# A change to a kernel

A Trainium2 kernel in Tile. Each change is traced through the code before it is run; then its result is given, and at the end why.

## The inputs

From the reference program:

~~~python
D_MODEL = 1024
BATCH = 1
SEQ = 1024
DEPTH = 1
DEC_BATCH = 1
DEC_SEQ = 32
PAST_LEN = 512
CHUNK = 64
N_HEADS = 16
HEAD_DIM = 64
ATTN_WIDTH = N_HEADS * HEAD_DIM
CONV_WIDTH = D_MODEL
CONV_K = 31
CONV_HIST = CONV_K - 1
Q_BLOCK = 128
EPS = 1e-6
OFF_Q = 0
OFF_K = OFF_Q + ATTN_WIDTH
OFF_V = OFF_K + ATTN_WIDTH
OFF_F = OFF_V + ATTN_WIDTH
OFF_GA = OFF_F + N_HEADS
OFF_UA = OFF_GA + ATTN_WIDTH
OFF_UB = OFF_UA + CONV_WIDTH
OFF_GB = OFF_UB + CONV_WIDTH
OFF_MA = OFF_GB + CONV_WIDTH
OFF_MB = OFF_MA + D_MODEL
IN_WIDTH = OFF_MB + D_MODEL
kernel_name = "fox_conformer_gated_hybrid_step"
_drawn_inputs = setup_inputs
def setup_inputs(seed: int = 0) -> dict:
    key = jax.random.key(seed)
    ks = jax.random.split(key, 20)
    nrm = lambda k, shape, scale: jax.random.normal(k, shape, jnp.float32) * scale
    return {
        "x_prompt": nrm(ks[0], (BATCH, SEQ, D_MODEL), 1.0),
        "x_sample": nrm(ks[1], (DEC_BATCH, DEC_SEQ, D_MODEL), 1.0),
        "cache_k": nrm(ks[2], (DEPTH, DEC_BATCH, PAST_LEN, N_HEADS, HEAD_DIM), 1.0),
        "cache_v": nrm(ks[3], (DEPTH, DEC_BATCH, PAST_LEN, N_HEADS, HEAD_DIM), 1.0),
        "cache_logf": jax.nn.log_sigmoid(nrm(ks[4], (DEPTH, DEC_BATCH, PAST_LEN, N_HEADS), 1.0) + 2.5),
        "state_conv": nrm(ks[5], (DEPTH, DEC_BATCH, CONV_HIST, CONV_WIDTH), 0.5),
        "norm_g": 1.0 + nrm(ks[6], (DEPTH, D_MODEL), 0.02),
        "w_in": nrm(ks[7], (DEPTH, D_MODEL, IN_WIDTH), D_MODEL ** -0.5),
        "b_f": jax.random.uniform(ks[8], (DEPTH, N_HEADS), jnp.float32, 1.0, 4.0),
        "q_g": 1.0 + nrm(ks[9], (DEPTH, HEAD_DIM), 0.02),
        "k_g": 1.0 + nrm(ks[10], (DEPTH, HEAD_DIM), 0.02),
        "w_dw": nrm(ks[11], (DEPTH, CONV_K, CONV_WIDTH), CONV_K ** -0.5),
        "b_dw": nrm(ks[12], (DEPTH, CONV_WIDTH), 0.02),
        "ln_g": 1.0 + nrm(ks[13], (DEPTH, CONV_WIDTH), 0.02),
        "ln_b": nrm(ks[14], (DEPTH, CONV_WIDTH), 0.02),
        "w_pa": nrm(ks[15], (DEPTH, ATTN_WIDTH, D_MODEL), ATTN_WIDTH ** -0.5),
        "w_pb": nrm(ks[16], (DEPTH, CONV_WIDTH, D_MODEL), CONV_WIDTH ** -0.5),
        "w_out": nrm(ks[17], (DEPTH, D_MODEL, D_MODEL), D_MODEL ** -0.5),
    }
def setup_inputs(seed=0):
    import zlib
    import numpy as np
    out = dict(_drawn_inputs(seed))
    spreads = {}
    factors = {'cache_logf': 6.42, 'q_g': 8.0, 'b_dw': 7.667, 'ln_g': 8.0, 'ln_b': 8.0}
    for name, (base, spread) in spreads.items():
        noise = np.random.default_rng([zlib.crc32(name.encode()), seed]).standard_normal(out[name].shape)
        drawn = base * np.exp(spread * noise) if base else spread * noise
        out[name] = __import__('jax').numpy.asarray(drawn.astype(out[name].dtype))
    for name, factor in factors.items():
        out[name] = (out[name] * factor).astype(out[name].dtype)
    return out
~~~

## The kernel

This version passes the check below. Parts that the changes do not touch are left out, as marked.

~~~python
from contextlib import ExitStack
import numpy as np
import concourse.bass as bass
import concourse.tile as tile
from concourse import mybir
F32 = mybir.dt.float32
F32R = mybir.dt.float32r
BF16 = mybir.dt.bfloat16
AF = mybir.ActivationFunctionType
ALU = mybir.AluOpType
AX = mybir.AxisListType
D = 1024
T = 1024
TS = 32
TT = T + TS
PAST = 512
H = 16
HD = 64
KT = 8
# ... lines 20 to 25 left out
R_U, R_V, R_T, R_S = 0.3, 0.25, 0.3, 0.15
HB = 264
HT = 2 * HB
# ... lines 29 to 32 left out
VC = 260
GROUPS = ("ua", "ub", "ga", "ma", "k", "q", "gb", "mb")
OUTW = ("pb", "pa", "out")
WIDX = {(g, f): i * 8 + f for i, g in enumerate(GROUPS + OUTW) for f in range(8)}
# ... lines 37 to 42 left out
def build(tc, xT, xt, wv, wf, ckT, cv, clT, stT, vec, cst, yT, kT, vO, lfO, cpT, csT):
# ... lines 44 to 46 left out
    def pool(name, bufs=1, stack=es, **kw):
# ... lines 48 to 56 left out
    s_g = {g: dram.tile([8, 128, TT], F32, name=f"s_{g}") for g in ("ma", "mb", "ga", "gb")}
# ... lines 58 to 67 left out
    def f32(ap):
        return ap.bitcast(F32)
    def load_raw(key, offset=2000):
        with tc.high_priority(offset=offset):
            rawp.append(rawp.pop(0))
            raw = rawp[-1].tile([128, KT, 128], F32, name="raw", tag="raw", bufs=1)
            nc.sync.dma_start(raw, wf[WIDX[key]])
        return raw
    def split_w(raw, offset=2000):
        with tc.high_priority(offset=offset):
            wh = wps[0].tile([128, KT, 128], F32R, name="wh", tag="wh")
            nc.scalar.copy(wh, raw)
            wl = wps[0].tile([128, KT, 128], F32R, name="wl", tag="wl")
            for k0, k1 in WSP:
                nc.gpsimd.tensor_sub(wl[:, k0:k1, :], raw[:, k0:k1, :], f32(wh[:, k0:k1, :]))
        return wh, wl
    def mms(ps, w, rh, rl, sl, kts=range(KT), first=True, last=True):
        wh, wl = w
        n, N = 0, 3 * len(kts)
        for kt in kts:
            for a, b in ((wh, rh), (wl, rh), (wh, rl)):
                nc.tensor.matmul(ps, a[:, kt, :], b(kt, sl), start=(first and n == 0), stop=(last and n == N - 1))
# ... lines 90 to 93 left out
    chores = []
    pace = {"tick": 0, "n": 0, "rate": 0.0, "credit": 0.0}
    def later(n, fn):
        pace["n"] += 1
        late.append((pace["tick"] + n, pace["n"], fn))
        late.sort(key=lambda e: e[:2])
    def beat():
        pace["tick"] += 1
        while late and late[0][0] <= pace["tick"]:
            late.pop(0)[2]()
        if taps or chores:
            pace["credit"] += pace["rate"]
        while pace["credit"] >= 0 and (taps or chores):
            if chores:
                cost, fn = chores.pop(0)
                fn()
            else:
                cost = taps.pop(0)() or 1.0
            pace["credit"] -= cost
# ... lines 113 to 138 left out
    xh = xp.tile([128, KT, TT], F32R, name="xh", tag="h")
    xl = xp.tile([128, KT, TT], F32R, name="xl", tag="l")
    X = lambda kt, sl: xh[:, kt, sl]
    XL = lambda kt, sl: xl[:, kt, sl]
# ... lines 143 to 147 left out
        def tile(self, *a, **k):
            self.n += 1
            return (pq if self.n % 5 == 4 else pjA).tile(*a, **k)
# ... lines 151 to 154 left out
    cvp = pool("cvp", 2, stack=pcv, side="right")
    pwp = ExitStack()
    wps.append(pool("wp", 2, stack=pwp, side="right"))
    rawp.append(wps[0])
# ... lines 159 to 170 left out
        with tc.high_priority(offset=3000):
# ... lines 172 to 202 left out
    def conv_taps(f):
# ... lines 204 to 216 left out
        taps.extend(items[:4] + pend + items[4:])
# ... lines 218 to 234 left out
    def u_steps(f, pj):
# ... lines 236 to 245 left out
        for g, ev in (("ub", ev_ub), ("ua", ev_ua)):
# ... lines 247 to 265 left out
    with tc.high_priority(offset=9000):
# ... lines 267 to 269 left out
        nc.sync.dma_start(raws[0], wf[WIDX["ub", 0]])
        nc.sync.dma_start(vec_t, vec)
        nc.sync.dma_start(raws[1], wf[WIDX["ua", 0]])
# ... lines 273 to 300 left out
    half = slice(0, D // 2), slice(D // 2, D)
# ... lines 302 to 311 left out
    def root(t0, nt):
        rs = rs9[:, t0:t0 + nt]
# ... lines 314 to 318 left out
    def scale(t, h, pool=False):
        r = rows(t)
        x, f = xtok[t][:r, half[h]], rs9[:r, t:t + 1]
# ... lines 322 to 326 left out
    def x_split(c, ws, u, jobs):
# ... lines 328 to 342 left out
        for kt in range(KT):
# ... lines 344 to 348 left out
            nc.scalar.mul(xh[:, kt, sl], pt[:, :n], vcol(V_NG, kt))
            nc.vector.scalar_tensor_tensor(xl[:, kt, sl], pt[:, :n], vcol(V_NG, kt), f32(xh[:, kt, sl]),
# ... lines 351 to 353 left out
            behind.append(lambda kt=kt: project(kt))
# ... lines 355 to 363 left out
    def low(i, p, eng):
# ... lines 365 to 368 left out
    squares(1, sl=half[0])
    squares(1, False, half[1], part)
    nc.vector.tensor_add(rs9[:, 1:2], rs9[:, 1:2], part)
    step = root(0, 2)
# ... lines 373 to 379 left out
    low(0, 0, nc.vector)
    steps_of = {}
    def rooted(t0, nt):
        steps_of[t0] = root(t0, nt)
# ... lines 384 to 388 left out
    plan.extend([("ub", 1), ("ua", 1)] + [("v", c) for c in range(4)] + [("ub", 2), ("ua", 2)])
    V, G = nc.vector, nc.gpsimd
    x_split(0, ws0, u0, {
        0: [lambda: low(1, 0, V), lambda: high(0, 1), lambda: low(0, 1, G)],
        1: [lambda: high(1, 1), lambda: low(1, 1, V), lambda: high(0, 2), lambda: low(0, 2, G)],
        2: [lambda: high(1, 2), lambda: low(1, 2, G), lambda: squares(2)],
# ... lines 395 to 413 left out
    rawp.extend(pool(f"rx{i}", 1, stack=prw, side="right") for i in range(2))
# ... lines 415 to 420 left out
    nc.vector.tensor_add(xsm, f32(xh[:, :, T:]), f32(xl[:, :, T:]))
    def split_v(c):
        wh2, wl2, raws2 = [], [], []
        for hf in range(2):
            with tc.high_priority(offset=1500):
                raw = vp.tile([128, 4, VC], F32, name="vraw", tag="vraw", bufs=2)
                nc.sync.dma_start(raw, wv[c, :, hf * 4:hf * 4 + 4, :])
                wh = vp.tile([128, 4, VC], F32R, name="vwh", tag="vwh", bufs=4)
                nc.scalar.copy(wh, raw)
                wl = vp.tile([128, 4, VC], F32R, name="vwl", tag="vwl", bufs=4)
                for k in (0, 2):
                    nc.gpsimd.tensor_sub(wl[:, k:k + 2, :], raw[:, k:k + 2, :], f32(wh[:, k:k + 2, :]))
            wh2.append(wh)
            wl2.append(wl)
            raws2.append(raw)
        def running():
# ... lines 437 to 441 left out
            pace["credit"] -= 1.3
            later(4, lambda: gathered(ps))
# ... lines 444 to 448 left out
            nc.vector.tensor_reduce(vs, v4.rearrange("p j n -> p n j"), axis=AX.X, op=ALU.add)
            nc.vector.tensor_copy(z[:TS, 8, 4 * c:4 * c + 4], vs[:, 256:])
            nc.sync.dma_start(vO[T:, 256 * c:256 * c + 256], vs[:, :256])
            nc.sync.dma_start(s_vs[:, 256 * c:256 * c + 256], vs[:, :256])
        later(14, running)
        return wh2, wl2
    pace["rate"] = R_U
    u_proj(1, pj)
    for c in range(4):
        if c == 2:
            while ("done", 0) not in sides:
                pump(1)
            def shifted():
                shift_of(sides["y", 0])
                taps[:0] = sums(0)
            later(6, shifted)
        pace["rate"] = R_V
        wh2, wl2 = split.pop(("v", c))
        for t in range(8):
            ps = pj.tile([128, 512], F32, name="pjv", tag="pj")
            n = 0
            for kt in range(KT):
                sl = slice(t * 128, t * 128 + 128)
                wh, wl = wh2[kt // 4][:, kt % 4, :], wl2[kt // 4][:, kt % 4, :]
                for a, b in ((xh[:, kt, sl], wh), (xl[:, kt, sl], wh), (xh[:, kt, sl], wl)):
                    nc.tensor.matmul(ps[:, :VC], a, b, start=(n == 0), stop=(n == 23))
                    n += 1
                beat()
            if t == 2:
                fetch()
            vf = vp.tile([128, 256], F32, name="vf", tag="vf", bufs=6)
            nc.scalar.copy(vf, ps[:, :256])
            vb = vp.tile([128, 4, 128], F32R, name="vb", tag="vb", bufs=5)
            nc.scalar.copy(vb[:, :, 0:64], ps[:, :256].rearrange("p (h d) -> p h d", h=4))
            nc.scalar.copy(z[:, t, 4 * c:4 * c + 4], ps[:, 256:260])
            nc.sync.dma_start(vO[t * 128:t * 128 + 128, 256 * c:256 * c + 256], vf)
            def low(ps=ps, vb=vb, t=t, c=c):
                nc.vector.tensor_sub(vb[:, :, 64:128], ps[:, :256].rearrange("p (h d) -> p h d", h=4),
                                     f32(vb[:, :, 0:64]))
                nc.sync.dma_start(s_v[t, :, 4 * c:4 * c + 4, :], f32(vb))
            later(3, low)
    pvw.close()
    pst = ExitStack()
    pt = pool("pt", 1, stack=pst)
    pw = pool("pw", 1, stack=pst)
    ptm = ExitStack()
    tm = pool("tm", 1, stack=ptm, side="right")
    t2 = [pt.tile([128, 4, HT], F32R, name=f"t2{a}") for a in "hl"]
    t3 = [pt.tile([128, 4, HT], F32R, name=f"t3{a}") for a in "hl"]
    t1f = tm.tile([128, 4, HT], F32, name="t1f")
    LO, HI = slice(0, HT), slice(HT, TT)
    def parts(dst, j, t, eng=None):
        nc.scalar.copy(dst[0][:, j, :], t)
# ... lines 502 to 517 stand in the diff
        if e:
            pairs += [("ub", e, "ua", e)]
        if i == 5:
            pairs += [("gb", 4, "gb", 5)]
    pairs += [("gb", 6, "gb", 7)] + [("ga", f, "ga", f + 1) for f in range(0, 8, 2)]
    NP = len(pairs)
    BP = 56
    LEAD = 22
    W = {}
    S0 = [0]
    def at(t, fn):
        later(t - pace["tick"], fn)
    def raws_of(i):
        if i >= NP:
            return
        g, f, g2, f2 = pairs[i]
        with tc.high_priority(offset=2500):
            w = W[i] = {}
            for a, key in (("a", (g, f)), ("b", (g2, f2))):
                w[a] = pw.tile([128, KT, 128], F32, name="raw" + a, tag="raw" + a, bufs=2)
                nc.sync.dma_start(w[a], wf[WIDX[key]])
            w["a11"], w["a12"] = w["a"][:, 0:4, :], w["a"][:, 4:8, :]
            w["a21"], w["a22"] = w["b"][:, 0:4, :], w["b"][:, 4:8, :]
    def w_sum(i, dst, x, y, own=None):
        w = W[i]
        if own:
            w[dst] = pw.tile([128, 4, 128], F32, name=own, tag=own)
        else:
# ... lines 546 to 552 stand in the diff
            wl = pw.tile([128, 4, 128], F32R, name="swl", tag="swl", bufs=4)
            nc.gpsimd.tensor_sub(wl, raw, f32(wh))
        W[i][k] = wh, wl
    def prepare(i):
        if i >= NP:
            return
        s = S0[0] + i * BP
# ... lines 560 to 568 stand in the diff
    def x_block(k0, s):
        return tuple((lambda kt, c, a=a: a[:, k0 + kt, s.start + c * HB:s.start + c * HB + HB]) for a in (xh, xl))
    OPS = {"b11": x_block(0, LO), "t1": x_block(0, HI), "b21": x_block(4, LO), "b22": x_block(4, HI)}
    def t_op(name, t):
        OPS[name] = tuple((lambda kt, c, a=a: a[:, kt, c * HB:c * HB + HB]) for a in t)
    t_op("t2", t2)
    t_op("t3", t3)
    raws_of(0)
    raws_of(1)
    S0[0] = pace["tick"] + 6 * KT
    prepare(0)
    for j in range(4):
        chores.append((0.0, lambda j=j: t_build(j)))
    pace["rate"] = R_T
    u_proj(2, pj)
    assert pace["tick"] == S0[0]
    while chores:
        chores.pop(0)[1]()
    t1 = (xh[:, 0:4, HI], xl[:, 0:4, HI])
    for j in range(4):
        parts(t1, j, t1f[:, j, :])
    ptm.close()
    prw.close()
    pwp.close()
    pps.close()
    pt4 = pool("pt4", 1, stack=pst)
    ev = pool("ev", 1, stack=pst)
    psW = pool("psW", 1, stack=pst, space=PS)
    t4 = [pt4.tile([128, 4, HT], F32R, name=f"t4{a}") for a in "hl"]
    t_op("t4", t4)
    pfp = ExitStack()
    pkq = ExitStack()
# ... lines 601 to 607 stand in the diff
    def bank(tag="B"):
        return psW.tile([128, 2, 512], F32, name="ps" + tag, tag=tag)
    def two(ap):
        return ap.rearrange("p (c n) -> p c n", c=2)
    def tile_t():
        return ev.tile([128, HT], F32, name="t", tag="t", bufs=3)
    def mul_u(u, half, a, b):
        if half:
            nc.vector.tensor_mul(u[:, 30 + HT:30 + T], a[:, :T - HT], b[:, :T - HT])
            nc.vector.tensor_mul(u[:, 60 + T:60 + T + TS], a[:, T - HT:], b[:, T - HT:])
        else:
            nc.vector.tensor_mul(u[:, 30:30 + HT], a, b)
    class Gates:
        def __init__(self, s, g, f, g2, f2):
            self.rows = (g, f), (g2, f2)
            self.fn = AF.Silu if g[0] == "g" else None
        def block(self, r, half, put):
            t = tile_t()
            put(t)
            g, f = self.rows[r]
            if self.fn is not None:
                nc.scalar.activation(t, t, self.fn)
            nc.sync.dma_start(s_g[g][f, :, HI if half else LO], t)
        def c11(self, b):
            t = tile_t()
            if self.fn is None:
                nc.scalar.copy(two(t), b)
            else:
                nc.scalar.activation(two(t), b, self.fn)
            g, f = self.rows[0]
            nc.sync.dma_start(s_g[g][f, :, LO], t)
    class Inputs:
        def __init__(self, s, g, f, g2, f2):
            self.f = f
            self.kept = {}
        def block(self, r, half, put):
            if not half:
                self.u = u = u_tile(self.f)
                put(u[:, 30:30 + HT])
                nc.vector.tensor_mul(u[:, 30:30 + HT], u[:, 30:30 + HT], self.sig)
                return
            t = tile_t()
            put(t)
            if r:
                self.ua = t
                return
            nc.scalar.activation(t, t, AF.Sigmoid)
            def end():
                mul_u(self.u, 1, self.ua, t)
                u_done(self.f)
            later(3, end)
        def c11(self, b):
            self.sig = tile_t()
            nc.scalar.activation(two(self.sig), b, AF.Sigmoid)
    class Keys:
        def __init__(self, s, g, f, g2, f2):
            self.f, self.s = f, s
            self.n = {}
        def tile(self, r):
            if r not in self.n:
                self.n[r] = kqps[0].tile([128, TT], F32, name="qn", tag=f"qn{r}")
            return self.n[r]
        def block(self, r, half, put):
            sl = HI if half else LO
            put(self.tile(r)[:, sl])
            self.norm(r, half)
        def c11(self, b):
            nc.scalar.copy(two(self.tile(0)[:, LO]), b)
            self.norm(0, 0)
        def norm(self, r, half):
            f, qn = self.f, self.tile(r)
            gv, dst, smp = (qg8, s_q, qs_t) if r else (vec_t[:, V_KG:V_KG + 1], s_k, ks_t)
# ... lines 680 to 690 stand in the diff
                nc.vector.tensor_sub(s[0], s[2], f32(s[1]))
            def root():
                pm = bank()
                for c in range(2):
# ... lines 695 to 701 stand in the diff
                nc.vector.scalar_tensor_tensor(qn[:, sl], qn[:, sl], gv, s[2], op0=ALU.mult, op1=ALU.mult)
            def out():
                nc.scalar.copy(s[1][:, :n], qn[:, o:o + n])
                nc.gpsimd.tensor_sub(s[0][:, :n], qn[:, o:o + n], f32(s[1][:, :n]))
                nc.sync.dma_start(dst[0, f * 128:(f + 1) * 128, o:o + n], f32(s[1][:, :n]))
                nc.sync.dma_start(dst[1, f * 128:(f + 1) * 128, o:o + n], f32(s[0][:, :n]))
                if not r:
# ... lines 709 to 715 stand in the diff
        s = S0[0] + i * BP
        assert pace["tick"] == s
        prepare(i + 1)
        at(s + 34, lambda: raws_of(i + 2))
        p = KIND.get(pairs[i][0], Gates)(s, *pairs[i])
        ps = {}
        kept = {}
        def p1_out():
            kept["v"] = ev.tile([128, HT], F32, name="v", tag="v")
            nc.scalar.copy(two(kept["v"]), ps[0])
        def n2_out():
            kept["n"] = ev.tile([128, HT], F32, name="n", tag="n")
            nc.vector.tensor_sub(two(kept["n"]), ps[1], two(kept["v"]))
        def v3_out():
            nc.vector.tensor_add(two(kept["v"]), ps[2], two(kept["n"]))
        def c22(t):
            nc.vector.tensor_sub(two(t), two(kept["v"]), ps[3])
        def c21(t):
            nc.vector.tensor_add(two(t), ps[2], two(kept["n"]))
# ... lines 735 to 743 stand in the diff
                ps[b] = bank("ABCD"[b])[:, :, :HB]
            for c in range(2):
                for kt in range(4):
                    for n, (a, x) in enumerate(((wh, oh), (wl, oh), (wh, ol))):
                        nc.tensor.matmul(ps[b][:, c, :], a[:, kt, :], x(kt, c), start=(first and kt == 0 and n == 0),
                                         stop=(kt == 3 and n == 2), skip_group_check=not first)
                    beat()
        del W[i]
    NZ = 9 * H
    zf = z.rearrange("p a b -> p (a b)")
    def small(name):
        return fps[0].tile([128, NZ], F32, name=name, tag=name)
    def log_sigmoid():
        fps.append(pool("fp", 1, stack=pfp, side="right"))
        lf = fps[0].tile([128, 9, H], F32, name="lf")
        lff = lf.rearrange("p a b -> p (a b)")
        az, ee, s2, ac = small("az"), small("ee"), small("s2"), small("ac")
        V = nc.vector
        ops = [
            lambda: V.tensor_add(z, z, vec_t[:, V_BF:V_BF + H].unsqueeze(1).broadcast_to([128, 9, H])),
            lambda: (V.scalar_tensor_tensor(az, zf, -1.0, zf, op0=ALU.mult, op1=ALU.max),
                     nc.scalar.activation(ee, az, AF.Exp, scale=-1.0)),
            lambda: V.tensor_scalar(ac, ee, 2.0, None, op0=ALU.add),
            lambda: V.reciprocal(ac, ac),
            lambda: V.tensor_mul(ee, ee, ac),
            lambda: V.tensor_mul(s2, ee, ee),
            lambda: V.tensor_scalar(ac, s2, 1.0 / 17, None, op0=ALU.mult),
        ]
        for m in range(7, 0, -1):
            ops.append(lambda m=m: V.scalar_tensor_tensor(ac, ac, 1.0 / (2 * m + 1), s2, op0=ALU.add, op1=ALU.mult))
        ops += [
            lambda: V.scalar_tensor_tensor(ac, ac, 1.0, ee, op0=ALU.add, op1=ALU.mult),
            lambda: V.tensor_scalar(az, zf, 0.0, None, op0=ALU.min),
            lambda: (V.scalar_tensor_tensor(lff, ac, -2.0, az, op0=ALU.mult, op1=ALU.add),
                     nc.sync.dma_start(lfO, lff)),
        ]
        chores.extend([(0.3, op) for op in ops])
        sides["lf"] = lf
    def forget_sums():
        lf = sides["lf"]
        lfT = fps[0].tile([H, TT], F32, name="lfT")
        def turned(c):
            pt = bank()[:, 0, :]
            for t in range(4 * c, min(4 * c + 4, 9)):
                r = 128 if t < 8 else TS
                nc.tensor.transpose(pt[:H, (t % 4) * 128:(t % 4) * 128 + r], lf[:r, t, :], ident[:r, :r])
            w = min(512, TT - c * 512)
            nc.vector.tensor_copy(lfT[:, c * 512:c * 512 + w], pt[:H, :w])
            if c == 2:
                forget_rows(lfT)
        for c in range(3):
            later(8 * c, lambda c=c: turned(c))
    def forget_rows(lfT):
# ... lines 797 to 814 left out
        def out():
# ... lines 816 to 819 left out
            for i, rw in enumerate((ch, cl)):
# ... lines 821 to 825 left out
        chores.extend(ops + [(0.0, out)])
    def to_keys():
        while chores:
            chores.pop(0)[1]()
        pfp.close()
        kqps.append(pool("kqp", 1, stack=pkq, side="right"))
    def tables_again():
        sides["tables"] = nc.scalar.preload_act_table_set("exp_and_others")
    def layernorm():
        shift = sides["shift"]
        def over_channels(acc, half):
            pm = bank()[:, :, :HB]
            for c in range(2):
                o = half * HT + c * HB
                nc.tensor.matmul(pm[:, c, :], ones_f, acc[:, o:o + HB], start=True, stop=True)
            return pm
        def means(half):
            sl = HI if half else LO
            nc.scalar.mul(two(mean[:, sl]), over_channels(mean, half), 1.0 / D)
        def spread(half):
            sl = HI if half else LO
            t = tile_t()
            nc.scalar.activation(t, mean[:, sl], AF.Square)
            pm = over_channels(rstd, half)
            nc.vector.scalar_tensor_tensor(two(rstd[:, sl]), pm, 1.0 / D, two(t), op0=ALU.mult, op1=ALU.subtract)
            nc.vector.tensor_scalar(rstd[:, sl], rstd[:, sl], EPS, None, op0=ALU.add)
        def root(half):
            sl = HI if half else LO
            v, y, w = rstd[:, sl], tile_t(), tile_t()
            nc.scalar.activation(y, v, AF.Ln)
            nc.scalar.activation(y, y, AF.Exp, scale=-0.5)
            nc.vector.tensor_copy(w, v)
            newton(v, w, y)
            nc.vector.tensor_add(mean[:, sl], mean[:, sl], shift[:, sl])
        return [lambda f=f, h=h: f(h) for f in (means, spread, root) for h in range(2)]
    class Head:
        def __init__(self, h):
            self.h = h
        def load(self):
            h = self.h
            hp = self.pool = hps[h % 2]
            self.q = [hp.tile([n, T], F32R, name=a, tag=a, bufs=1) for a, n in (("QA", 68), ("QB", 128), ("KA", 68),
                                                                        ("KB", 128))]
            QA, QB, KA, KB = self.q
            hs = slice(64 * h, 64 * h + 64)
            nc.sync.dma_start(f32(QB[0:64]), s_q[1, hs, :])
            nc.sync.dma_start(f32(QB[64:128]), s_q[0, hs, :])
            nc.sync.dma_start(f32(KB[0:64]), s_k[0, hs, :])
            nc.sync.dma_start(f32(KB[64:128]), s_k[1, hs, :])
            nc.sync.dma_start(f32(QA[0:64]), s_q[0, hs, :])
            nc.sync.dma_start(f32(QA[64:68]), s_aq[h])
            nc.sync.dma_start(f32(KA[0:64]), s_k[0, hs, :])
            nc.sync.dma_start(f32(KA[64:68]), s_ak[h])
            if h == 0:
                self.load_v()
        def load_v(self):
            h = self.h
            self.V = self.pool.tile([128, 8, 128], F32R, name="V", tag="V", bufs=1)
            nc.sync.dma_start(f32(self.V), s_v[:, :, h, :].rearrange("b t d -> t b d"))
    p2 = ExitStack()
    pcl = ExitStack()
    hps, cps = [], []
    heads = [Head(h) for h in range(H)]
# ... lines 889 to 897 stand in the diff
    def ln_begin():
        taps.extend(pend)
        pend.clear()
        print('taps left', len(taps))
# ... lines 902 to 908 stand in the diff
        pcv.close()
        hps.append(pool("hp0", 1, stack=p2, side="right"))
        heads[0].load()
        cps.append(pool("cpl", 2, stack=pcl, side="right"))
    def c_tile(f, t):
        b = {}
        def load():
            b["y"], b["g"] = y, g = [cps[0].tile([128, TT], F32, name=a, tag=a) for a in ("y3", "g3")]
            nc.sync.dma_start(y, s_y[f])
            nc.sync.dma_start(g, s_g["gb"][f])
        def norm():
            nc.vector.tensor_sub(b["y"], b["y"], mean)
            nc.vector.tensor_mul(b["y"], b["y"], rstd)
        def silu():
            nc.scalar.activation(b["y"], b["y"], AF.Silu, bias=vcol(V_LNB, f), scale=vcol(V_LNG, f))
# ... lines 924 to 934 stand in the diff
        products(i)
    while late:
        pace["tick"] += 1
        while late and late[0][0] <= pace["tick"]:
            late.pop(0)[2]()
    assert not taps and not chores
    tables_again()
    order.close()
    pcl.close()
    pst.close()
    es.enter_context(tc.manual_schedule(engines={E.PE}))
    wps[:] = [pool("wpB", 2)]
    rawp[:] = wps
    pq = pool("pq", 1, space=PS)
    sg = pool("sg")
    psS = pool("psS", 2, stack=p2, space=PS)
    psT = pool("psT", 3, stack=p2, space=PS)
    hps.append(pool("hp1", 1, stack=p2, side="right"))
    ap = pool("ap", 2, stack=p2, side="right")
    c_h = xp.tile([128, KT, TT], F32R, name="c_h", tag="h")
    c_l = xp.tile([128, KT, TT], F32R, name="c_l", tag="l")
    def c_half(f):
        c = ap.tile([128, TT], F32, name="c3", tag="c3")
        nc.sync.dma_start(c, s_y[f])
        nc.scalar.copy(c_h[:, f, :], c)
        nc.gpsimd.tensor_sub(c_l[:, f, :], c, f32(c_h[:, f, :]))
    def pb_steps(f):
        def ev(c, sl, ps):
            t = sg.tile([128, CH], F32, name="smb", tag="smb", bufs=3)
            nc.sync.dma_start(t, s_g["mb"][f, :, sl])
            with tc.issue_after(sides["tables"].ins):
                nc.scalar.activation(t, t, AF.Tanh, scale=0.5)
            nc.vector.scalar_tensor_tensor(t, t, 1.0, ps, op0=ALU.add, op1=ALU.mult)
            nc.sync.dma_start(s_ya[f, :, sl], t)
        return steps(("pb", f), lambda kt, sl: c_h[:, kt, sl], lambda kt, sl: c_l[:, kt, sl], pq, ev)
    def filler():
        for f in range(8):
            yield from pb_steps(f)
    flow = filler()
    plan.extend(("pb", f) for f in range(1, 8))
    left = [8 * 24]
    def fill(n, whole=False):
        for _ in range(n):
            left[0] -= 1
            if next(flow, None) and not whole:
                break
    class Sample:
        def __init__(self, g):
            self.g = g
        def load(self):
            g = self.g
            self.kc = kc = ap.tile([128, 2, PAST], F32, name="kc", tag="kc", bufs=1)
            nc.sync.dma_start(kc, ckT[2 * g:2 * g + 2].rearrange("a p n -> p a n"))
# ... lines 988 to 992 left out
        def scores(self):
            g, kc, pf = self.g, self.kc, self.pf
            ps = psS.tile([128, 2, 512], F32, name="psS", tag="S")
            for j in range(4):
                rows = slice(64 * (j % 2), 64 * (j % 2) + 64)
                q = qs_t[rows, 2 * g + j // 2, :]
                nc.tensor.matmul(ps[32 * j:32 * j + 32, 0, :], q, kc[rows, j // 2, :], start=True, stop=True)
# ... lines 1000 to 1011 left out
        def turn(self):
            pf = self.pf
            self.pts = pts = ap.tile([128, 7, 128], F32, name="pts", tag="kc", bufs=1)
# ... lines 1015 to 1035 left out
    class Block:
        def __init__(self, head, i):
            self.head, self.i = head, i
        def scores(self):
            i = self.i
            QA, QB, KA, KB = self.head.q
            nk = (i + 1) * 128
            qsl = slice(i * 128, i * 128 + 128)
            ps = psS.tile([128, 2, 512], F32, name="psS", tag="S")
            nb = 1 if nk <= 512 else 2
            w = nk // nb
            wm = max(w, 256)
            for b in range(nb):
                ksl = slice(b * w, b * w + wm)
                nc.tensor.matmul(ps[:, b, :wm], QB[:, qsl], KB[:, ksl], start=True, stop=False)
                nc.tensor.matmul(ps[:, b, :wm], QA[:, qsl], KA[:, ksl], start=False, stop=True)
            diag = ps[:, nb - 1, w - 128:w]
            nc.vector.tensor_add(diag, diag, cmask)
            nm = ap.tile([128, 3], F32, name="nm", tag="nm", bufs=6)
            nc.vector.tensor_reduce(nm[:, 0:1], ps[:, :nb, :w], axis=AX.XY, op=ALU.max, negate=True)
            self.P = P = ap.tile([128, T], F32, name="P", tag="P", bufs=LA)
            with tc.issue_after(sides["tables"].ins):
                nc.scalar.activation(P[:, :nk].rearrange("p (b w) -> p b w", b=nb), ps[:, :nb, :w], AF.Exp,
                                     bias=nm[:, 0:1], accum_out=nm[:, 1:2])
            nc.vector.reciprocal(nm[:, 2:3], nm[:, 1:2])
            nc.gpsimd.tensor_scalar(P[:, :nk], P[:, :nk], nm[:, 2:3], 1.0, op0=ALU.mult, op1=ALU.mult)
        def turn(self):
            i, P = self.i, self.P
            if i % 2 == 0:
                tg = f"{(i // 2) % 2}"
                pth, ptl = [ap.tile([128, i + 2, 256], F32R, name=a, tag=a + tg, bufs=1) for a in ("pth", "ptl")]
                nc.gpsimd.memset(f32(pth[:, i + 1, 0:128]), 0.0)
                nc.gpsimd.memset(f32(ptl[:, i + 1, 0:128]), 0.0)
                self.head.p = pth, ptl
            self.p = self.head.p
            pth, ptl = self.p
            qo = slice((i % 2) * 128, (i % 2) * 128 + 128)
            for u in range((i + 4) // 4):
                nj = min(4, i + 1 - 4 * u)
                pt = psT.tile([128, 512], F32, name="ptr2", tag="T")
                for j in range(nj):
                    nc.tensor.transpose(pt[:, 128 * j:128 * j + 128],
                                        P[:, 128 * (4 * u + j):128 * (4 * u + j) + 128], ident)
                p3 = pt[:, :128 * nj].rearrange("p (j q) -> p j q", j=nj)
                js = slice(4 * u, 4 * u + nj)
                nc.scalar.copy(pth[:, js, qo], p3)
                nc.vector.tensor_sub(ptl[:, js, qo], p3, f32(pth[:, js, qo]))
        def values(self):
            if self.i % 2 == 0:
                return
            c, e = self.i // 2, self.head.h % 2
            pth, ptl = self.p
            V, ot = self.head.V, self.head.ot
            njb = 2 * c + 2
            po = psT.tile([128, 512], F32, name="po", tag="T")
            for j in range(njb):
                nc.tensor.matmul(po[:, :256], V[:, j, :], pth[:, j, :], start=(j == 0), stop=False)
                nc.tensor.matmul(po[:, :256], V[:, j, :], ptl[:, j, :], start=False, stop=(j == njb - 1))
            osl = slice(c * 256, c * 256 + 256)
            own = slice(64 * e, 64 * e + 64)
            oth = slice(64 - 64 * e, 128 - 64 * e)
            nc.scalar.copy(ot[own, osl], po[oth, :256])
# ... lines 1098 to 1104 stand in the diff
                    nc.sync.dma_start(s_o[self.head.h // 2, :, :T], ot)
    seq = []
    for h in heads:
        seq += [Block(h, i) for i in range(8)]
        if h.h - 1 in SAT:
            seq.insert(len(seq) - 7, Sample(SAT.index(h.h - 1)))
    def start(b):
        if getattr(b, "i", 1) == 0:
            h = b.head
            if h.h % 2 == 0:
                h.ot = heads[h.h + 1].ot = ap.tile([128, T], F32, name="ot", tag="ot", bufs=2)
# ... lines 1116 to 1123 stand in the diff
        if n + LA < len(seq):
            start(seq[n + LA])
        if n + LA + 2 < len(seq) and getattr(seq[n + LA + 2], "i", 1) == 0:
# ... lines 1127 to 1135 stand in the diff
            heads[seq[n - 2].head.h + 1].load_v()
    for b in seq[-2:]:
        if pending(b):
            b.values()
    while left[0] > 24:
        fill(1)
    p2.close()
    p3 = ExitStack()
    pj3 = pool("pj3", 7, stack=p3, space=PS)
    pap = pool("pap", 1, stack=p3, side="right")
    ah = pap.tile([128, KT, TT], F32R, name="ah", tag="h")
    al = pap.tile([128, KT, TT], F32R, name="al", tag="l")
    class Banks3:
        n = 0
        def tile(self, *a, **k):
            self.n += 1
            return (pq if self.n % 8 == 0 else pj3).tile(*a, **k)
    pjC = Banks3()
    sg2 = pool("sg2", 4, stack=p3, side="right")
    bg = pool("bg", 5, stack=p3, side="right")
    rawp.extend(pool(f"rw{i}", 1, stack=p3, side="right") for i in range(2))
    def big(name):
        return bg.tile([128, TT], F32, name=name, tag="big")
    gs = sg2.tile([128, 8, TS], F32, name="gs", bufs=1)
    nc.sync.dma_start(gs, s_g["ga"][:, :, T:].rearrange("f p n -> p f n"))
    nc.vector.tensor_mul(os_t, os_t, gs)
    def a_half(f):
        a = big("a3")
        nc.sync.dma_start(a[:, :T], s_o[f, :, :T])
        nc.vector.tensor_copy(a[:, T:], os_t[:, f, :])
        nc.scalar.copy(ah[:, f, :], a)
        nc.vector.tensor_sub(al[:, f, :], a, f32(ah[:, f, :]))
    for f in range(8):
        a_half(f)
    fill(24, True)
    def outproj(g, rh, rl, mk):
        w = split_w(load_raw((g, 0)))
        pss = [pjC.tile([128, CH], F32, name="pj", tag="pj") for _ in range(3)]
        for kt in range(KT):
            for c in range(3):
                mms(pss[c], w, rh, rl, csl(c), range(kt, kt + 1), kt == 0, kt == KT - 1)
        ev = mk(0)
        with tc.high_priority(offset=4000):
            for c in range(3):
                ev(c, csl(c), pss[c])
        for f in range(1, 8):
            proj((g, f), rh, rl, pjC, mk(f))
    mh = xp.tile([128, KT, TT], F32R, name="mh", tag="h")
    ml = xp.tile([128, KT, TT], F32R, name="ml", tag="l")
    def mk_pa(f):
        sma, yb = big("sma"), big("yb")
        nc.sync.dma_start(sma, s_g["ma"][f])
        nc.scalar.activation(sma, sma, AF.Tanh, scale=0.5)
        nc.sync.dma_start(yb, s_ya[f])
# ... lines 1190 to 1210 left out
def layouts(x_prompt, x_sample, cache_k, cache_v, cache_logf, state_conv, norm_g, w_in, b_f, q_g, k_g,
# ... lines 1212 to 1217 left out
    W = a["w_in"][0]
    off = {"q": 0, "k": D, "v": 2 * D, "f": 3 * D, "ga": 3 * D + H, "ua": 4 * D + H, "ub": 5 * D + H,
           "gb": 6 * D + H, "ma": 7 * D + H, "mb": 8 * D + H}
    def tiles(w):
        return w.reshape(8, 128, 8, 128).transpose(2, 1, 0, 3)
    ws = [W[:, off[g]:off[g] + D] for g in GROUPS] + [a["w_pb"][0], a["w_pa"][0], a["w_out"][0]]
    wf = c(np.concatenate([tiles(w) for w in ws], axis=0))
    wvv = W[:, off["v"]:off["v"] + D].reshape(8, 128, 4, 256)
    wvf = W[:, off["f"]:off["f"] + H].reshape(8, 128, 4, 4)
# ... lines 1227 to 1274 left out
~~~

## The check

Each version is built for the chip and then run in the instruction-level simulator with its race detector on. The run must end, and the outputs must be finite and agree with the reference within bounds. A version can fail by a data race, a semaphore race, a deadlock, NaN or inf, wrong values, a read of memory that it has not written, or a refusal by the build. The simulator fills memory that was never written with NaN and refuses most reads of bytes that still belong to an earlier tile. Tile gives a tile its slot at its first write; tiles of one tag take their slots in the order in which the code first writes them, while other ready work may be reordered; a deadlock over slots is found when the kernel is built.

## Change 1, to the kernel above

~~~diff
--- before.py
+++ after.py
@@ -502,16 +502,17 @@
         (eng or nc.vector).tensor_sub(dst[1][:, j, :], t, f32(dst[0][:, j, :]))
     def t_build(j):
         b11, b12, b22 = [tm.tile([128, HT], F32, name=a, tag=a, bufs=2) for a in ("b11", "b12", "b22")]
-        for b, k, s in ((b11, j, LO), (b12, j, HI), (b22, 4 + j, HI)):
-            nc.gpsimd.tensor_add(b, f32(xh[:, k, s]), f32(xl[:, k, s]))
+        for b, k in ((b12, j), (b22, 4 + j)):
+            nc.gpsimd.tensor_add(b, f32(xh[:, k, HI]), f32(xl[:, k, HI]))
         t1 = t1f[:, j, :]
-        chores.extend([
+        chores[:0] = [
+            (0.4, lambda: nc.vector.tensor_add(b11, f32(xh[:, j, LO]), f32(xl[:, j, LO]))),
             (0.4, lambda: nc.vector.tensor_sub(t1, b11, b12)),
             (0.4, lambda: nc.vector.tensor_sub(b12, b12, b22)),
             (0.4, lambda: (parts(t3, j, b12), nc.vector.tensor_add(b22, b22, t1))),
             (0.4, lambda: parts(t2, j, b22)),
-        ])
-    pairs = [("ub", 3, "ua", 3), ("gb", 0, "gb", 1), ("gb", 2, "gb", 3)]
+        ]
+    pairs = [("gb", 0, "gb", 1), ("ub", 3, "ua", 3), ("gb", 2, "gb", 3)]
     for i, e in enumerate((4, 5, 0, 6, 0, 7, 0, 0)):
         m = "ma" if i < 4 else "mb"
         pairs += [("k", i, "q", i), (m, 2 * i % 8, m, 2 * i % 8 + 1)]
@@ -546,7 +547,7 @@
             w[dst] = w[y]
         nc.vector.tensor_add(w[dst], w[x], w[y])
     def w_split(i, k):
-        raw = W[i][PROD[k][0]]
+        raw = W[i][prods(i)[k][0]]
         with tc.high_priority(offset=2000):
             wh = pw.tile([128, 4, 128], F32R, name="swh", tag="swh", bufs=4)
             nc.scalar.copy(wh, raw)
@@ -560,9 +561,11 @@
         at(s - 30, lambda: w_sum(i, "s1", "a21", "a22", "s1"))
         at(s - 27, lambda: w_sum(i, "s2", "s1", "a11", "s2"))
         at(s - 24, lambda: w_sum(i, "s3", "a11", "a21"))
-        at(s + 23, lambda: w_sum(i, "s4", "s2", "a12"))
+        at(s + (23 if i else 16), lambda: w_sum(i, "s4", "s2", "a12"))
         for k in range(7):
             at(s + 8 * k - LEAD, lambda k=k: w_split(i, k))
+    def prods(i):
+        return PROD if i else PROD[:5] + (PROD[6], PROD[5])
     PROD = (("a11", "b11", 0, True, True), ("s2", "t2", 1, True, True), ("s3", "t3", 2, True, True),
             ("s1", "t1", 3, True, True), ("a12", "b21", 0, False, True), ("a22", "t4", 2, False, True),
             ("s4", "b22", 3, False, True))
@@ -601,7 +604,7 @@
     fps, kqps = [], []
     def t4_build(j):
         b, c = [ev.tile([128, HT], F32, name="t", tag="t", bufs=3) for _ in range(2)]
-        nc.gpsimd.tensor_add(b, f32(xh[:, 4 + j, LO]), f32(xl[:, 4 + j, LO]))
+        nc.vector.tensor_add(b, f32(xh[:, 4 + j, LO]), f32(xl[:, 4 + j, LO]))
         nc.vector.tensor_add(c, f32(t2[0][:, j, :]), f32(t2[1][:, j, :]))
         nc.vector.tensor_sub(b, b, c)
         parts(t4, j, b)
@@ -680,11 +683,11 @@
             sl = HI if half else LO
             o = sl.start
             n = T - HT if half else HT
-            t0 = self.s + {(1, 1): 36, (0, 0): 62, (1, 0): 72, (0, 1): 97}[r, half]
+            t0 = self.s + {(1, 1): 36, (0, 0): 62, (1, 0): 72, (0, 1): 82}[r, half]
             s = []
             def square():
-                s.extend(kqps[0].tile([128, HT], F32R, name=a, tag=a, bufs=2) for a in ("sa", "sb"))
-                s.append(kqps[0].tile([128, HT], F32, name="sf", tag="sf", bufs=2))
+                s.extend(kqps[0].tile([128, HT], F32R, name=a, tag=a, bufs=3) for a in ("sa", "sb"))
+                s.append(kqps[0].tile([128, HT], F32, name="sf", tag="sf", bufs=1))
                 nc.scalar.activation(s[2], qn[:, sl], AF.Square)
                 nc.scalar.copy(s[1], s[2])
             def low():
@@ -695,7 +698,7 @@
                     cs = slice(c * HB, c * HB + HB)
                     nc.tensor.matmul(pm[:, c, :HB], bones, s[1][:, cs], start=True, stop=False)
                     nc.tensor.matmul(pm[:, c, :HB], bones, s[0][:, cs], start=False, stop=True)
-                s[2] = ri = kqps[0].tile([128, HT], F32, name="sf", tag="sf", bufs=2)
+                s[2] = ri = kqps[0].tile([128, HT], F32, name="sf", tag="sf", bufs=1)
                 nc.scalar.activation(two(ri), pm[:, :, :HB], AF.Ln, bias=eps_t, scale=1.0 / HD)
                 nc.scalar.activation(ri, ri, AF.Exp, scale=-0.5)
             def scaled():
@@ -709,7 +712,7 @@
                     nc.sync.dma_start(kT[f, :, sl], qn[:, sl])
                 if half:
                     nc.gpsimd.tensor_scalar(smp[:, f, :], qn[:, T:TT], 1.0, 1.0, op0=ALU.mult, op1=ALU.mult)
-            for d, fn in ((0, square), (3, low), (15, root), (20, scaled), (24, out)):
+            for d, fn in ((0, square), (3, low), (15 if (r, half) == (1, 1) else 22, root), (22 if (r, half) == (1, 1) else 28, scaled), (32, out)):
                 at(t0 + d, fn)
     KIND = {"k": Keys, "ub": Inputs}
     def products(i):
@@ -735,9 +738,9 @@
         def c12(t):
             nc.vector.tensor_sub(two(t), ps[3], two(kept["n"]))
         for t, fn in ((9, p1_out), (18, n2_out), (26, v3_out), (34, lambda: p.block(1, 1, c22)),
-                      (42, lambda: p.c11(ps[0])), (50, lambda: p.block(1, 0, c21)), (58, lambda: p.block(0, 1, c12))):
+                      (42, lambda: p.c11(ps[0])), (50 if i else 58, lambda: p.block(1, 0, c21)), (58 if i else 50, lambda: p.block(0, 1, c12))):
             at(s + t, fn)
-        for k, (wn, xn, b, first, last) in enumerate(PROD):
+        for k, (wn, xn, b, first, last) in enumerate(prods(i)):
             wh, wl = W[i].pop(k)
             oh, ol = OPS[xn]
             if first:
@@ -889,9 +892,9 @@
     ones_f = cvp.tile([128, 128], F32, name="ones_f", tag="ones", bufs=1)
     pace["rate"] = 0.0
     for j in range(4):
-        later(6 + 5 * j, lambda j=j: t4_build(j))
+        later(4 + 7 * j, lambda j=j: t4_build(j))
     s = S0[0]
-    at(s + 28, lambda: pace.update(rate=R_S, credit=0.0))
+    at(s + 32, lambda: pace.update(rate=R_S, credit=0.0))
     at(s + 36, log_sigmoid)
     at(s + BP + 36, forget_sums)
     at(s + 3 * BP + 26, to_keys)
@@ -902,7 +905,7 @@
         pump(len(taps))
     lns = s + (NP - 5) * BP
     at(lns + 18, ln_begin)
-    for n, d in enumerate((22, 30, 40, 50, 58, 66)):
+    for n, d in enumerate((36, 44, 80, 88, 94, 102)):
         at(lns + d, lambda n=n: ln[n]())
     def to_heads():
         pkq.close()
@@ -924,11 +927,11 @@
         def out():
             nc.vector.tensor_mul(b["y"], b["y"], b["g"])
             nc.sync.dma_start(s_y[f], b["y"])
-        for d, fn in ((0, load), (24, norm), (32, silu), (38, out)):
+        for d, fn in ((0, load), (20, norm), (27, silu), (31, out)):
             at(t + d, fn)
-    at(lns + 74, to_heads)
+    at(lns + 106, to_heads)
     for f in range(8):
-        c_tile(f, lns + 76 + 22 * f)
+        c_tile(f, lns + 108 + 20 * f)
     nc.vector.memset(ones_f, 1.0)
     ln = layernorm()
     for i in range(NP):
@@ -1098,7 +1101,7 @@
             nc.vector.tensor_add(ot[own, osl], ot[own, osl], po[own, :256])
             if e == 1:
                 if c == 0:
-                    self.head.g = ap.tile([128, T], F32, name="ga", tag="kc", bufs=1)
+                    self.head.g = ap.tile([128, T], F32, name="ga", tag="ga", bufs=1)
                     nc.sync.dma_start(self.head.g, s_g["ga"][self.head.h // 2, :, :T])
                 nc.vector.tensor_mul(ot[:, osl], ot[:, osl], self.head.g[:, osl])
                 if c == 3:
@@ -1116,8 +1119,6 @@
         b.scores()
     def pending(b):
         return isinstance(b, Sample) or b.i % 2
-    for f in range(8):
-        c_half(f)
     for b in seq[:LA]:
         start(b)
     for n, b in enumerate(seq):
@@ -1127,9 +1128,13 @@
             seq[n + LA + 2].head.load()
         if n + LA + 3 < len(seq) and isinstance(seq[n + LA + 3], Sample):
             seq[n + LA + 3].load()
-        if n >= 16:
-            fill(1 + n % 2)
+        if n % 2 == 0 and n < 16:
+            c_half(n // 2)
+        if n >= 18:
+            fill(1)
         b.turn()
+        if n >= 18 and n % 2:
+            fill(1)
         if n >= 2 and pending(seq[n - 2]):
             seq[n - 2].values()
         if n >= 2 and getattr(seq[n - 2], "i", 0) == 7 and seq[n - 2].head.h + 1 < H:
~~~

### Trace

**Step 1. The diff, in order.**
- `t_build`: `b11` moves from gpsimd to a vector chore. The chores go in at the front of `chores`. Tags b11/b12/b22, two slots each.
- `pairs`: ("gb",0,1) becomes pair 0 and ("ub",3,"ua",3) pair 1.
- `w_split` takes `prods(i)`. Pair 0 swaps products 5 and 6, and its `s4` sum moves to s+16.
- `t4_build`: one add goes to vector, at ticks 4, 11, 18, 25.
- `norm`: (0,1) starts at 82, sa/sb have 3 slots and sf 1, with new delays.
- `products`: in pair 0 the events at 50 and 58 swap.
- `rate` moves to s+32; layernorm, `to_heads` and `c_tile` move.
- The `ga` tile gets its own tag.
- `c_half` is spread over n=0..14; fills start at n=18 and are split around `turn`.

**Step 2. t_build.** Can `b11` be read before it is written? `fn()` runs `t_build(0)`, which puts five chores ahead of `t_build(1)`. The first writes `b11`, the second reads it. All of j=0 is traced before j=1, so two slots per tag are ample. `while chores: chores.pop(0)[1]()` drains inserted chores too, and only then does `parts(t1, j, ...)` overwrite `xh[..HI]`. In the new add both inputs are SBUF tiles over 128 partitions, so they start in one quadrant; the Trainium skill's VectorE page warns of a hang only for inputs that start in different quadrants. Nothing is left open here.

**Step 3. Pair 0's product order.** `PROD[:5] + (PROD[6], PROD[5])` gives a11, s2, s3, s1, a12, s4, a22. Each product takes 8 beats (2 c by 4 kt). s4 accumulates into bank tile 3 on ticks 40–48 and a22 into tile 2 on 48–56. `c12` reads `ps[3]`, now at 50, after s4. `c21` reads `ps[2]`, now at 58, after a22. `c22` at 34 reads `ps[3]` before s4 is traced, as its formula needs. Pair 1 first writes C at tick 72 and the tag "n" tile at 74; `c21` at 58 is earlier. PSUM accumulation stays in the same bank with `start=False`, and each c has its own 2 KiB bank, so no other group's start clears its bits.

**Step 4. Weights of pair 0.** `s4` has no `own`, so `w[dst] = w[y]` makes it overwrite `a12`. Is `a12` split by then? k=4 splits at 32−22 = s+10, the sum is at s+16, and k=5 (s4) splits at s+18. That order is right. k=6 (a22) splits at s+26, and `raws_of(2)` takes that raw slot at s+34. For i≥1 the times 23 and 26 remain. `W[i].pop(k)` uses the same index as `w_split`, so the operands agree. `prods` reads `PROD` only when called, after its definition.

**Step 5. t4.** The builds at S0+4, 11, 18, 25 each use two "t" tiles of three. The first read is a22 at tick 48. All four j are traced earlier. Pair 0's first `tile_t` is at 34.

**Step 6. Pair 1 as Inputs.** ua lives from 56+34 to 56+61, sig from 56+42 to 56+50, and the last t from 56+58 to 56+61. At most three "t" tiles are live by the printed lines. `self.sig` at 42 precedes its read at 50, because the swap is for i=0 only. `u_done(3)` falls at 117 instead of 61; u4 first appears at pair 5 (tick 280+50). The u tiles' slots are in left-out lines, but a later write of u3 gives earlier taps more time.

**Step 7. The Keys norm with sf in one slot.** Ticks from the pair's start:
- (1,1): square 36, low 39, root 51, scaled 58, out 68.
- (0,0): 62, 65, 84, 90, 94.
- (1,0): 72, 75, 94, 100, 104.
- (0,1): 82, 85, 104, 110, 114.

sf tiles in write order are 36, 51, 62, 72, 82, 84, 94, 104. One pair overlaps: the tile of 82 is last read by `low` at 85, while root at 84 wants the slot. Is this a cycle? Root's `Ln` on scalar waits for the vector `tensor_sub(s[0], s[2], f32(s[1]))` of tick 85. That sub needs the Square and copy of tick 82, and a slot of sa. sa's fourth tile needs the first's release, whose readers end at 68. The sub needs nothing from root at 84, so the waiting runs one way. Root's other need, `pm`, is a PE product of ready halves. The ri of 84 is read at 90, before 94; that of 94 at 100, before 104; the last at 110. The next Keys pair is at least two pairs on, with its square at 148.

**Step 8. sa/sb and qn.** Live spans are 36–68, 62–94, 72–104, 82–114: three at most, and three slots exist. qn1 is next written at 112+34, after 114. Order within sa and sb is the same for all r.

**Step 9. Bank B.** It has one slot. `ps[1]` holds it from tick 8 to `n2_out` at 18. Modulo 56, roots fall at 51, 28, 38, 48; layernorm at 36, 44, 24, 32; `turned` at 36, 44, 52. None lies inside 8–18. The root at 104 is read by `Ln`, whose sf slot is free at 100; the next product 1 starts at 120.

**Step 10. Layernorm and heads.** `ln_begin` at 18 comes before means at 36. Spread at 80 and 88 reads `ones_f` before `pcv.close()` at 106. Root ends at 102, and the first `norm` is at 128. The last Keys pair starts at lns−112, so its last out is at lns+2; `pkq.close()` at 106 and the `s_q`/`s_k` loads follow. `c_tile(7)` ends at 108+140+31 = 279, below 280. y3 and g3 have two slots; a third load comes at +40, after out at +31. gb 6/7 rows end near lns+58, before the load at 228.

**Step 11. log_sigmoid.** Seventeen chores cost 5.1; ticks 36 to 92 give 56 × 0.15 = 8.4. A tap's debt of about 1 still leaves `lf` written before `turned(0)`.

**Step 12. Attention.** Is `c_h` read unwritten? `c_half(7)` comes at n=14 and the first `fill` at n=18. PE runs in code order there, and `c_half` needs no PE work beyond the finished products. c3's two slots recycle on scalar and gpsimd reads. With four samples, fills make about 171 of 192, and `fill(24, True)` covers the rest; SAT's length is left out, but `while left[0] > 24` tops up a shorter run.

**Step 13. The ga tag.** It is written at c=0 of an odd head and last read at c=3. Taking it off "kc" removes a slot wait. It adds 4096 bytes per partition to `ap`, and `kqp` grows by one 2112-byte tile. The totals need left-out pools and LA, so neither sum can be formed. This remains an open space risk.

**Step 14. Weighing.** No printed line gives a race, a cycle, an early read or a wrong operand. The riskiest new access is the single sf slot at ticks 82–85; it is likely closed by `nc.vector.tensor_sub(s[0], s[2], f32(s[1]))`, whose inputs depend on nothing after tick 82. A refusal for space ranks next, then a deadlock around sf. The forecast is a pass.

Verdict before the run: it passes the check (chance of passing: 75 in 100).

### Result

The version passed the check.

## Why change 1 passed

A near version deadlocked:

~~~text
DeadlockException: Deadlock detected!
Tile u_3949 (needed by I-3950, InstMemset from kernel.py::227) is waiting for a slot of tag 'u' (without tag= or offset=, a tile's tag is its name) of pool 'cvp' (bufs=2); all of that tag's slots are held by u_2095, u_2880.
Tile b11_2122 (needed by I-2127, InstTensorTensor from kernel.py::507) is waiting for a slot of tag 'b11' (without tag= or offset=, a tile's tag is its name) of pool 'tm' (bufs=2); all of that tag's slots are held by b11_2110, b11_2116.
[cut]
~~~

From that version to this one:

~~~diff
--- before.py
+++ after.py
@@ -505,12 +505,12 @@
         for b, k in ((b12, j), (b22, 4 + j)):
             nc.gpsimd.tensor_add(b, f32(xh[:, k, HI]), f32(xl[:, k, HI]))
-        nc.vector.tensor_add(b11, f32(xh[:, j, LO]), f32(xl[:, j, LO]))
         t1 = t1f[:, j, :]
-        chores.extend([
+        chores[:0] = [
+            (0.4, lambda: nc.vector.tensor_add(b11, f32(xh[:, j, LO]), f32(xl[:, j, LO]))),
             (0.4, lambda: nc.vector.tensor_sub(t1, b11, b12)),
             (0.4, lambda: nc.vector.tensor_sub(b12, b12, b22)),
             (0.4, lambda: (parts(t3, j, b12), nc.vector.tensor_add(b22, b22, t1))),
             (0.4, lambda: parts(t2, j, b22)),
-        ])
+        ]
     pairs = [("gb", 0, "gb", 1), ("ub", 3, "ua", 3), ("gb", 2, "gb", 3)]
     for i, e in enumerate((4, 5, 0, 6, 0, 7, 0, 0)):
~~~

The easiest place to break was `t_build`, where tags b11, b12 and b22 have two slots for four values of j. In the near version `t_build` wrote b11 at once with `nc.vector.tensor_add`, and `chores.extend` put the readers behind the still-queued `t_build` calls. So j=0, 1 and 2 were built before `nc.vector.tensor_sub(t1, b11, b12)` of j=0, the first release of a b11 slot. The message shows it: `b11_2122`, needed by I-2127, waits on `b11_2110` and `b11_2116`, the third tile against the first two. The stuck add and the releasing sub are both on vector, which `tc.manual_schedule` keeps in written order, so the add likely blocked the sub; the `u` wait is likely work stuck behind it, which the cut message does not show.

Here `chores[:0] = [` runs all five chores of j before the next `t_build`, and the b11 add is itself the first of them, so j=2 asks for a slot only after j=0 was read. In the kernel before change 1, `chores.extend` also stood, but gpsimd wrote b11: gpsimd waited while vector ran the releasing subs. The rule, from the check's text and the message: a slot's release must not be ordered behind the write that waits for it.

On a chip. No chip run of this version is shown, and a pass in the simulator leaves that open.

The trace in hindsight. The forecast was right. Step 2 decided it: all of j=0 is traced before j=1, so two slots suffice. It did not say that the write and its releasing read now share vector, which `tc.manual_schedule` keeps in written order, which is why that order matters. The recounts agree, among them lns + 2 for the last Keys output, 279 for the last c_tile, 17 chores at cost 5.1, and 114 + 57 = 171 fills. The pass settles the two doubts ranked in step 14, space and the single sf slot, for this build. Step 12 rested on four samples, with SAT left out; step 13 could not form its totals, and step 6 left the u slots unseen.

To carry over. When a write into a rotating tag moves onto the engine that also runs the reads releasing its slots, and `tc.manual_schedule` fixes that engine's order, check that queued builders do not emit more writes than slots ahead of the first such read; trace the list's insertion order by hand.
